# A change to a kernel

A Trainium2 kernel in raw Bass. Each change is traced through the code before it is run; then its result is given, and at the end why.

## The inputs

From the reference program:

~~~python
D_MODEL = 1024
BATCH = 1
SEQ = 512
DEPTH = 2
CHUNK = 64
D_MIX = D_MODEL
D_CONV = D_MIX // 2
D_POOL = D_MIX - D_CONV
CONV_HEADS = 8
CONV_WIDTH = 31
POOL_WINDOWS = (2, 4, 8, 16)
N_POOL_GROUPS = len(POOL_WINDOWS)
POOL_GROUP = D_POOL // N_POOL_GROUPS
D_IN = 2 * D_CONV + D_POOL
PEER_HEADS = 8
N_KEYS = 128
N_EXPERTS = N_KEYS * N_KEYS
D_KEY = 256
D_HALF = D_KEY // 2
PEER_TOPK = 16
PEER_BLOCK = 128
EPS = 1e-6
kernel_name = "hybrid_conv_pool_peer_encoder"
_drawn_inputs = setup_inputs
def setup_inputs(seed: int = 0) -> dict:
    key = jax.random.key(seed)
    ks = jax.random.split(key, 24)
    f32 = jnp.float32
    D = D_MODEL
    def nrm(k, shape, scale):
        return jax.random.normal(k, shape, f32) * scale
    return {
        "x": nrm(ks[0], (BATCH, SEQ, D), 1.0),
        "c": nrm(ks[1], (BATCH, D), 1.0),
        "w_ada": nrm(ks[2], (DEPTH, D, 6 * D), 0.5 * D ** -0.5),
        "b_ada": nrm(ks[3], (DEPTH, 6 * D), 0.02),
        "norm1_g": 1.0 + nrm(ks[4], (DEPTH, D), 0.05),
        "norm2_g": 1.0 + nrm(ks[5], (DEPTH, D), 0.05),
        "w_in": nrm(ks[6], (DEPTH, D, D_IN), D ** -0.5),
        "w_out": nrm(ks[7], (DEPTH, D_MIX, D), D_MIX ** -0.5),
        "conv_w": nrm(ks[8], (DEPTH, CONV_WIDTH, D_CONV), CONV_WIDTH ** -0.5),
        "conv_b": nrm(ks[9], (DEPTH, D_CONV), 0.02),
        "conv_ln_g": 1.0 + nrm(ks[10], (DEPTH, D_CONV), 0.05),
        "conv_ln_b": nrm(ks[11], (DEPTH, D_CONV), 0.02),
        "pool_w": nrm(ks[12], (DEPTH, N_POOL_GROUPS, POOL_GROUP, POOL_GROUP), POOL_GROUP ** -0.5),
        "pool_b": nrm(ks[13], (DEPTH, N_POOL_GROUPS, POOL_GROUP), 0.02),
        "pool_scale": 1.0 + nrm(ks[14], (DEPTH, D_POOL), 0.1),
        "peer_wq": nrm(ks[15], (DEPTH, D, PEER_HEADS * D_KEY), D ** -0.5),
        "peer_keys": nrm(ks[16], (DEPTH, PEER_HEADS, 2, N_KEYS, D_HALF), D_HALF ** -0.5),
        "peer_u": nrm(ks[17], (DEPTH, N_EXPERTS, D), D ** -0.5),
        "peer_v": nrm(ks[18], (DEPTH, N_EXPERTS, D), (PEER_HEADS * PEER_TOPK) ** -0.5),
        "final_g": 1.0 + nrm(ks[19], (D,), 0.05),
    }
def setup_inputs(seed=0):
    import zlib
    import numpy as np
    out = dict(_drawn_inputs(seed))
    spreads = {}
    factors = {'norm1_g': 3.355,
     'norm2_g': 8.0,
     'conv_b': 8.0,
     'conv_ln_g': 5.498,
     'conv_ln_b': 8.0,
     'pool_b': 8.0,
     'peer_wq': 2.858,
     'peer_keys': 2.828,
     'peer_u': 3.158,
     'peer_v': 2.842}
    for name, (base, spread) in spreads.items():
        noise = np.random.default_rng([zlib.crc32(name.encode()), seed]).standard_normal(out[name].shape)
        drawn = base * np.exp(spread * noise) if base else spread * noise
        out[name] = __import__('jax').numpy.asarray(drawn.astype(out[name].dtype))
    for name, factor in factors.items():
        out[name] = (out[name] * factor).astype(out[name].dtype)
    return out
~~~

## The kernel

This version passes the check below. Parts that the changes do not touch are left out, as marked.

~~~python
from contextlib import ExitStack
import concourse.bass as bass
from concourse import mybir
ALU = mybir.AluOpType
ACT = mybir.ActivationFunctionType
AX_X = mybir.AxisListType.X
F32 = mybir.dt.float32
F32R = mybir.dt.float32r
F16 = mybir.dt.float16
U32 = mybir.dt.uint32
I32 = mybir.dt.int32
P = 128
# ... lines 13 to 15 left out
COL_CONVB, COL_LNG, COL_LNB, COL_POOLB, COL_POOLS, COL_CONVW = 64, 68, 72, 76, 80, 84
def hybrid_encoder(nc, x_in, c_in, ada_t, win_t, wout_t, wq_t, u_t, v_t, keys_in, poolw_in, small_in,
                   finalg_in, ident_in, out):
    DEPTH, N_ADA = ada_t.shape[0], ada_t.shape[1]
    D = ada_t.shape[3]
    KC = D // P
    LAST = DEPTH - 1
    T = x_in.shape[2]
    N_WIN, N_WOUT, N_WQ, N_U, N_V = (w.shape[1] for w in (win_t, wout_t, wq_t, u_t, v_t))
    CONV = N_WIN // 3
    TAPS = 31
    WINDOWS = (2, 4, 8, 16)
    HEADS, TOPK = N_WQ // 2, 16
    SEGS = 2 * HEADS
    TT = T // P
    EPS = 1e-6
    RING = 4
# ... lines 33 to 36 left out
    ADDED = 5
# ... lines 38 to 40 left out
    EARLY_LATER = 4
    LATER_SLOTS = 4
    UPAD, ZPAD = TAPS - 1, max(WINDOWS)
    stages, base = {}, 0
    for name, n in (("win", N_WIN), ("wout", N_WOUT), ("wq", N_WQ), ("u", N_U), ("v", N_V)):
        assert n % RING == 0
        stages[name] = base
        base += n
    CHUNKS = base
# ... lines 50 to 60 stand in the diff
    PICKS = HEADS * TOPK
    GROUPS = P // EXTRA
    EXTRA_TURNS = PICKS // GROUPS
    TURNS = EXTRA_TURNS + PICKS
    ROWS = 4
    EARLY_ROWS = 12
    FETCHED = TURNS - EARLY_ROWS
    TOK = 8
    GTOK = 64
    GBLOCKS = TG // GTOK
    EARLY, LATE = RETRIEVING + 2 * RING, TG // TOK
    G_OF = [(GBLOCKS + 1) // 2, GBLOCKS // 2]
    EARLY_FROM = 12
    FULL_FROM = EARLY_FROM + EARLY_ROWS
    CELLS_AHEAD = 5
    assert ROWS == RING and EARLY_ROWS <= N_U - EARLY - LATE
# ... lines 77 to 83 stand in the diff
    g_dram = nc.dram_tensor("g_scratch", [GBLOCKS, P, N_U, GTOK], F32, kind="Internal").ap()
    ctx = ExitStack()
    with ctx:
# ... lines 87 to 101 left out
        u_pad = sb("u_pad", [P, CONV, UPAD + T])
        z_pad = sb("z_pad", [P, CONV, ZPAD + T])
        keys = sb("keys", [P, SEGS * P])
# ... lines 105 to 107 left out
        iota_b = sb("iota_b", [P, P], F16)
# ... lines 109 to 112 left out
        mod_sum = sb("mod_sum", [P, N_ADA])
# ... lines 114 to 119 left out
        def part(at, n):
            return scratch[:, at * T:(at + n) * T]
# ... lines 122 to 130 left out
        def tap(i):
            return part(8 + i // TT, 1)[:, i % TT * P:(i % TT + 1) * P] if i < TAPS else \
                part(31, 1)[:, (i - TAPS) * P:(i - TAPS + 1) * P]
        ada = part(16, 8).rearrange("p (s c) -> p s c", c=D)
        q_t = part(0, 16).rearrange("p (n t) -> p n t", t=T)
        ada_next = part(0, 2 * NEXT_SLOTS).rearrange("p (s c) -> p s c", c=D)
# ... lines 137 to 143 stand in the diff
        u_flat, z_flat = (t[:, :, :].rearrange("p c t -> p (c t)") for t in (u_pad, z_pad))
        own_rows = [u_flat[:, 0:D], u_flat[:, D:2 * D], z_flat[:, 0:D], part(24, 2)]
        own_i, own_e, own_g, own_w = (z_flat[:, D + n * TURNS:D + (n + 1) * TURNS] for n in range(4))
# ... lines 147 to 149 left out
        i1_t, i2_t, ghi_t, glo_t = (keys_h[:, n * T:n * T + TG] for n in range(4))
        iota_side = keys_h[:, 4 * T:4 * T + P * SIDE].rearrange("p (i j) -> p i j", j=SIDE)
        iota_rank = keys_h[:, 5 * T:5 * T + TOPK * TOPK].rearrange("p (i k) -> p i k", k=TOPK)
        keys_v = keys[:, :].rearrange("p (s k) -> p s k", k=P)
# ... lines 154 to 181 stand in the diff
        tile_used = [sem(f"tile_used{s}") for s in range(RING)]
        x_landed, const_landed, cond_landed = sem("x_landed"), sem("const_landed"), sem("cond_landed")
        small_landed, poolw_landed, keys_landed = sem("small_landed"), sem("poolw_landed"), sem("keys_landed")
# ... lines 185 to 193 left out
        next_landed = [sem(f"next_landed{s}") for s in range(NEXT_SLOTS)]
        next_used = [sem(f"next_used{s}") for s in range(NEXT_SLOTS)]
        later_landed = [sem(f"later_landed{s}") for s in range(LATER_SLOTS)]
        later_used = [sem(f"later_used{s}") for s in range(LATER_SLOTS)]
# ... lines 198 to 204 left out
        q_ready, score_product, score_ready = sem("q_ready"), sem("score_product"), sem("score_ready")
# ... lines 206 to 213 left out
        g_landed = [sem(f"g_landed{s}") for s in range(2)]
        w_step, v_high, w_ready = sem("w_step"), sem("v_high"), sem("w_ready")
# ... lines 216 to 234 left out
        def settle(eng):
            eng.nop(nofuse=True)
        block = ctx.enter_context(nc.Block())
        @block.sync
        def _(sp):
            sp.dma_start(x[:, :, :], x_in).then_inc(x_landed, 16)
            sp.dma_start(cond[:, :], c_in.to_broadcast([P, D])).then_inc(cond_landed, 16)
            sp.dma_start(finalg[:, :], finalg_in).then_inc(const_landed, 16)
            sp.dma_start(ident[:, :], ident_in).then_inc(const_landed, 16)
            with sp.Fori(0, ADA_FIRST // RING) as r:
                for s in range(RING):
                    sp.wait_ge(ada_used[s], r + 1)
                    sp.dma_start(ada[:, s, :], ada_t[0, RING * r + s]).then_inc(ada_landed[s], 16)
            def load_tile(l, src, i, first, n):
                sp.wait_ge(tile_used[n % RING], ROUNDS * l + first + (n // RING + 1))
                sp.dma_start(ring[:, n % RING, :], src[l, i]).then_inc(tile_landed[n % RING], 16)
            def load_later(n):
                sp.wait_ge(later_used[n % LATER_SLOTS], n // LATER_SLOTS + 1)
                sp.dma_start(later(n), ada_t[0, ADA_FIRST + n]).then_inc(later_landed[n % LATER_SLOTS], 16)
            with sp.Fori(0, DEPTH) as l:
# ... lines 255 to 263 left out
                with sp.If(l < 1):
                    sp.wait_ge(lo_ready_h, KC)
                    for n in range(EARLY_LATER, KC):
                        load_later(n)
                    for n in range(N_WOUT):
                        load_later(KC + 2 * n)
                        load_later(KC + 2 * n + 1)
                        if n < N_WOUT - RING:
# ... lines 272 to 290 stand in the diff
                def up_rounds(start, end):
                    with sp.Fori(start, end) as r:
# ... lines 293 to 301 stand in the diff
                        for half in range(2):
                            for s in range(RING):
                                load_next(q + 1, RING * half + s)
                            up_round(2 * q + (NEXT_FROM + half))
# ... lines 306 to 318 stand in the diff
                    sp.wait_ge(g_stored[b], 16 * G_OF[b] * l + 16 * G_OF[b] + 16)
# ... lines 320 to 335 stand in the diff
            sp.wait_ge(out_stored, 16 * KC)
        @block.tensor
        def _(pe):
# ... lines 339 to 346 left out
            def sum_square(n_norm, k):
                pe.wait_ge(squared, KC * n_norm + (k + 1))
                mm = sums(sq, k, k, KC - 1)
                if k == KC - 1:
                    mm.then_inc(summed, 1)
            def spread_roots(n_root):
                pe.wait_ge(roots_made, n_root + 1)
                for a in range(TT):
                    root_a = norm_tmp[:, 1, 2 * TT + a:2 * TT + a + 1]
                    mm = pe.matmul(bank[:, 1, a * P:(a + 1) * P], root_a.to_broadcast([P, P]), ident[:, :],
                                   start=True, stop=True)
                mm.then_inc(spread, 1)
            def first_two(l, stage, order, h_base):
# ... lines 360 to 370 left out
                for n in range(2):
                    for i, k in enumerate(order):
                        if n == 0:
                            pe.wait_ge(lo_ready_h, 3 * KC * l + h_base + (i + 1))
                        mm = pe.matmul(bank[:, 2 + n, :], w_hi[:, n, k * P:(k + 1) * P], h_lo[:, k, :],
# ... lines 376 to 419 left out
            with pe.Fori(0, DEPTH) as l:
# ... lines 421 to 429 left out
                for k in range(TAPS):
                    mm = pe.matmul(bank[:, 1, :], tap(k), u_pad[:, CONV - 1, k:k + T], start=(k == 0), stop=(k == TAPS - 1))
                mm.then_inc(conv_last, 1)
# ... lines 433 to 436 left out
                for i in range(SHARED):
                    k = TAPS - SHARED + i
                    mm = pe.matmul(bank[:, 2, :], tap(TAPS + i), u_pad[:, CONV - 2, k:k + T],
                                   start=(i == 0), stop=(i == SHARED - 1))
                mm.then_inc(conv_part, 1)
                for n, j in enumerate([0, 1, CONV - 1, CONV - 2]):
# ... lines 443 to 446 left out
                    mm = sums(conv_y, n, j, CONV - 1)
                mm.then_inc(ln_summed, 1)
                pool_half(l, 0)
                pe.wait_ge(centered, CONV * l + CONV)
                for j in range(CONV):
                    pe.wait_ge(ln_squared, CONV * l + (j + 1))
                    mm = sums(sq, j, j, CONV - 1)
                mm.then_inc(ln_summed, 1)
# ... lines 455 to 462 left out
                for n, k in enumerate([0] + list(range(ADDED + 1, KC))):
                    pe.wait_ge(squared, KC * (2 * l + 1) + (k + 1))
                    mm = sums(sq, n, k, KC - ADDED - 1)
# ... lines 466 to 489 stand in the diff
                        up_chunk(r, s)
                pe.wait_ge(gate_ready, l + 1)
                for n, src in enumerate((i1_f, i2_f, gate)):
                    for a in range(TT):
                        mm = pe.transpose(bank[:, 2 + n, a * P:(a + 1) * P], src[:, a, :], ident[:, :])
                mm.then_inc(turned, 1)
                for s in range(RING):
                    up_chunk(RETRIEVING // RING + 1, s)
                with pe.Fori(0, LATE // RING) as r:
                    for s in range(RING):
# ... lines 500 to 502 left out
                        pe.wait_ge(gate_copied, LATE * l + RING * r + s + 1)
                        for j in range(TOK):
# ... lines 505 to 511 stand in the diff
                        up_chunk(r, s)
                def down_chunk(r, s, first=False):
                    b = s % 2
                    wait_hi(pe, l, r, stages["v"] + s)
                    pe.wait_ge(w_ready, N_V * l + RING * r + (s + 1 + RING))
                    for k in list(range(2, KC)) + [0, 1]:
                        if first and k == 0:
                            pe.wait_ge(gelu_done, N_U * l + N_U + 2)
# ... lines 520 to 523 left out
                    for k in range(KC):
                        mm = pe.matmul(bank[:, k, 0:TD], w_lo[:, b, k * P:(k + 1) * P], v_hi[:, b, 0:TD],
                                       start=False, stop=False)
                    mm.then_inc(chunk_done, 1)
# ... lines 528 to 539 left out
                pe.wait_ge(w_ready, N_V * l + RING * r + (s + 1 + RING))
# ... lines 541 to 555 left out
        def _(act):
            def copy(to, of):
                return act.activation(to, of, ACT.Copy)
# ... lines 559 to 574 left out
            with act.Fori(0, DEPTH) as l:
# ... lines 576 to 606 left out
                for n in range(N_WIN):
# ... lines 608 to 618 left out
                    for i in range(PE_TAPS * n // (N_WIN - 1), min(PE_TAPS * (n + 1) // (N_WIN - 1), PE_TAPS)):
                        j, k = (CONV - 1, i) if i < TAPS else (CONV - 2, i - SHARED)
                        at = COL_CONVW + j * TAPS + k
                        act.activation(tap(i), ident[:, :], ACT.Copy, scale=small[:, at:at + 1]).then_inc(taps_made, 1)
# ... lines 623 to 637 left out
                def split_mix(j):
                    act.wait_ge(mix_a_ready, CONV * l + (j + 1))
                    copy(h_hi[:, j, :], mix[:, j, :]).then_inc(hi_ready_h, 1)
# ... lines 641 to 652 left out
                square(2 * l + 1, KC - 1)
                hi(0, stages["wout"] + N_WOUT + 1)
# ... lines 655 to 670 stand in the diff
                    act.wait_ge(gelu_done, N_U * l + RING * r + (s + 3))
                    act.dma_start(ga_dram[RING * r + s], norm_tmp[:, s, :]).then_inc(ga_stored[s], 16)
# ... lines 673 to 677 left out
                act.wait_ge(retrieved, TT * l + TT)
# ... lines 679 to 685 left out
                for g in range(GROUPS):
                    for own, of in zip((own_i, own_e, own_g), (extra_i, extra_e, extra_g)):
                        act.dma_start(own[g * EXTRA:(g + 1) * EXTRA, 0:EXTRA_TURNS],
                                      of[P - EXTRA:P, g * EXTRA_TURNS:(g + 1) * EXTRA_TURNS]).then_inc(own_spread, 16)
                def gate_block(pair, b):
                    for n in range(GCH):
# ... lines 692 to 695 left out
                        act.wait_ge(gate_product, LATE * l + 2 * GCH * pair + (GCH * b + n + 3))
                        if n == 0:
                            act.wait_ge(g_stored[b], 16 * G_OF[b] * l + 16 * pair + 16)
# ... lines 699 to 806 left out
        def _(dve):
# ... lines 808 to 830 left out
            def modulate_later(n):
                dve.wait_ge(later_landed[n % LATER_SLOTS], 16 * (n // LATER_SLOTS) + 16)
                dve.scalar_tensor_tensor(later(n), later(n), 1.0, cond[:, :], ALU.mult, ALU.mult,
                                         accum_out=mod_sum[:, ADA_FIRST + n:ADA_FIRST + n + 1])\
                   .then_inc(later_used[n % LATER_SLOTS], 1)
            def wait_later(n):
                for s in range(LATER_SLOTS):
                    dve.wait_ge(later_used[s], n // LATER_SLOTS + 1)
# ... lines 839 to 848 left out
            def count(ins):
                steps[0] += 1
                ins.then_inc(dve_step, 1)
            def rstd(l, n_root, width):
# ... lines 853 to 856 left out
                for a in range(TT):
                    cols = slice(a * P, (a + 1) * P)
                    ins = dve.scalar_tensor_tensor(norm_tmp[:, 2, cols], bank[:, 0, cols], 1.0 / width, ident[:, :],
# ... lines 860 to 866 left out
                dve.scalar_tensor_tensor(r, t, 1.5, r, ALU.add, ALU.mult).then_inc(roots_made, 1)
# ... lines 868 to 878 left out
            with dve.Fori(0, DEPTH) as l:
# ... lines 880 to 889 left out
                with dve.If(l < 1):
                    first_modulation(ADA_EARLY, ADA_FIRST // RING)
                dve.wait_ge(small_landed, 16 * l + 16)
# ... lines 893 to 899 stand in the diff
                def gains(which, col, gain):
                    dve.scalar_tensor_tensor(coef[:, which, :], mod[:, col:col + KC], 1.0, small[:, gain:gain + KC],
                                             ALU.add, ALU.mult).then_inc(coef_ready, 1)
# ... lines 903 to 923 left out
                dve.tensor_tensor(pool_bias[:, :], small[:, COL_POOLB:COL_POOLB + CONV],
                                  small[:, COL_POOLS:COL_POOLS + CONV], ALU.mult).then_inc(pool_bias_ready, 1)
# ... lines 926 to 988 left out
                for j in range(CONV):
                    dve.scalar_tensor_tensor(conv_y[:, j, :], bank[:, 0, :], -1.0 / (CONV * P), conv_y[:, j, :],
                                             ALU.mult, ALU.add).then_inc(centered, 1)
# ... lines 992 to 996 left out
                for j in range(CONV):
                    dve.tensor_tensor(conv_y[:, j, :], conv_y[:, j, :], r, ALU.mult).then_inc(normed, 1)
# ... lines 999 to 1003 left out
                for n in range(N_WOUT):
# ... lines 1005 to 1011 left out
                    dve.scalar_tensor_tensor(x[:, n, :], bank[:, 2 + n % 6, :], mod[:, 2 * KC + n:2 * KC + n + 1],
                                             x[:, n, :], ALU.mult, ALU.add).then_inc(x_new, 1)
# ... lines 1014 to 1019 left out
                with dve.If(l < 1):
                    modulate_later(3 * KC - 1)
                wait_later(3 * KC)
                add_bias(3 * KC, 2 * KC)
# ... lines 1024 to 1035 stand in the diff
                        count(make(s))
                    dve.wait_ge(dve_step, STEPS * l + (FIRST + steps[0]))
                    settle(dve)
                def top16(n, values, spare, v_of, i_of):
                    every(n, lambda s: dve.max(v_of(s)[:, 0:8], values(s)))
                    every(n, lambda s: dve.max_index(i_of(s)[:, 0:8], v_of(s)[:, 0:8], values(s)))
# ... lines 1042 to 1054 stand in the diff
                bj_v = bj.rearrange("p (s k) -> p s k", k=TOPK)
                nexts = [0]
                def next_modulation(n):
                    settle(dve)
# ... lines 1059 to 1077 stand in the diff
                                            v2[:, :, 1, :].unsqueeze(2).to_broadcast(wide), ALU.add))
                    link(dve.tensor_tensor(big_c[:, :, at:CANDS].rearrange("p h (i j) -> p h i j", j=NARROW),
                                           v2[:, :, 0, ROWS_WIDE:TOPK].unsqueeze(3).to_broadcast(narrow),
                                           v2[:, :, 1, 0:NARROW].unsqueeze(2).to_broadcast(narrow), ALU.add))
# ... lines 1082 to 1094 stand in the diff
                    link(dve.tensor_copy(jb_f, jb_u))
                    link(dve.scalar_tensor_tensor(ja_f, jb_f, float(ROWS_WIDE - at // NARROW), ja_f, ALU.add, ALU.max))
                    count(dve.tensor_copy(ranks_2[:, :, 0, :], heads(ja_f)))
                    link(dve.tensor_scalar(j_at, ja_f, float(NARROW), float(at - NARROW * ROWS_WIDE), ALU.mult, ALU.add))
                    link(dve.scalar_tensor_tensor(j_at, ja_f, float(WIDE), j_at, ALU.mult, ALU.min))
                    link(dve.tensor_tensor(ranks_2[:, :, 1, :], heads(j_f), heads(j_at), ALU.subtract))
# ... lines 1101 to 1107 stand in the diff
                                               ALU.add))
                        half //= 2
                    eq_2 = eq_4.rearrange("p (h e) i k -> p h e i k", e=2)
                    for e, to in enumerate((i1_f, i2_f)):
# ... lines 1112 to 1129 stand in the diff
                for row, cell in ((row_f, cell_f), (row_x, cell_x)):
                    ins = dve.tensor_scalar(cell, row, float(T), own_token[:, 0:1], ALU.mult, ALU.add)
# ... lines 1132 to 1150 left out
                with dve.Fori(0, LATE // RING) as r:
                    for s in range(RING):
# ... lines 1153 to 1157 left out
                        cols = bass.ds(RING * TOK * r + s * TOK, TOK)
                        shape = [P, TOK // SIDE, P, SIDE]
                        def along(of):
# ... lines 1161 to 1167 stand in the diff
                           .then_inc(hot_ready, 1)
                OF_SLOT = FETCHED // ROWS
                WEIGHED = 2 + OF_SLOT
                def weigh(n):
                    for s in range(ROWS):
                        dve.wait_ge(cells_landed[s], 16 * OF_SLOT * l + 16 * n + 16)
                    cols = bass.ds(ROWS * n + EARLY_ROWS, ROWS)
                    dve.tensor_tensor(own_w[:, cols], own_w[:, cols], own_g[:, cols], ALU.mult).then_inc(own_weighed, 1)
                def add(n, s, to):
# ... lines 1177 to 1179 left out
                    dve.scalar_tensor_tensor(to, own_rows[s], own_w[:, bass.ds(ROWS * n + (EARLY_ROWS + s), 1)], to,
                                             ALU.mult, ALU.add).then_inc(rows_used, 1)
# ... lines 1182 to 1198 left out
                           .then_inc(tile_used[s], 1)
                for b in range(2):
# ... lines 1201 to 1212 stand in the diff
                    dve.tensor_tensor(v_lo[:, b, 0:TD], ga_in[:, s, 0:TD], v_hi[:, b, 0:TD].bitcast(F32), ALU.subtract)\
                       .then_inc(w_ready, 1)
# ... lines 1215 to 1217 left out
                def step(r, s, own, last=False):
                    low_halves(r, s)
                    if not last:
# ... lines 1221 to 1230 stand in the diff
                    add(0 * l, s, own_x)
                def four_adds(r, s):
# ... lines 1233 to 1235 left out
                def five_adds(r, s):
                    four_adds(r + 0 * l, s)
                    if s == 1:
# ... lines 1239 to 1244 stand in the diff
                                if m % ROWS == 0:
# ... lines 1246 to 1259 stand in the diff
                dve.wait_ge(early_used, EARLY_ROWS * l + EARLY_ROWS)
                dve.wait_ge(rows_used, FETCHED * l + FETCHED + ROWS)
                dve.nop().then_inc(own_done, 1)
                for k in range(KC):
                    dve.wait_ge(down_done, KC * l + (k + 1))
                    dve.scalar_tensor_tensor(x[:, k, :], bank[:, k, :], mod[:, 5 * KC + k:5 * KC + k + 1],
                                             x[:, k, :], ALU.mult, ALU.add).then_inc(x_new, 1)
# ... lines 1267 to 1270 left out
def kernel(**inputs):
# ... lines 1272 to 1275 left out
    D = inputs["w_ada"].shape[1]
    KC = D // P
# ... lines 1278 to 1293 left out
        "wq_t": tiles(a["peer_wq"]),
# ... lines 1295 to 1315 left out
~~~

## The check

Each version is built for the chip and then run in the instruction-level simulator with its race detector on. The run must end, and the outputs must be finite and agree with the reference within bounds. A version can fail by a data race, a semaphore race, a deadlock, NaN or inf, wrong values, a read of memory that it has not written, or a refusal by the build. The simulator fills memory that was never written with NaN and refuses most reads of bytes that still belong to an earlier tile.

## Change 1, to the kernel above

~~~diff
--- before.py
+++ after.py
@@ -50,11 +50,13 @@
     ROUNDS = CHUNKS // RING
     NEXT_SLOTS = 8
     NEXT_FROM = 3
-    NEXT_ROUNDS = (N_ADA - NEXT_SLOTS) // RING
+    OWN_ADA = KC
+    N_NEXT = OWN_ADA + N_ADA
+    NEXT_ROUNDS = (N_NEXT - NEXT_SLOTS) // RING
     ADA_FIRST = 2 * KC
-    LATER = N_ADA - ADA_FIRST
+    LATER = N_ADA - ADA_FIRST - OWN_ADA
     ADA_EARLY = 2
-    RETRIEVING = 14 * N_U // 32
+    RETRIEVING = 10 * N_U // 32
     EXTRA = 16
     TG = T - P
     TD = TG - EXTRA
@@ -77,7 +79,7 @@
     assert RING * (FULL_FROM - 1) + 5 * (N_V // RING - FULL_FROM) == FETCHED
     GCH = GTOK // TOK
     PER_BANK = 512 // P
-    SIDE = 4
+    SIDE = 2
     WIDE, NARROW, ROWS_WIDE = 16, 4, 3
     CANDS = ROWS_WIDE * WIDE + (TOPK - ROWS_WIDE) * NARROW
     ga_dram = nc.dram_tensor("ga_scratch", [N_U, P, T], F32, kind="Internal").ap()
@@ -137,7 +139,8 @@
         scores = part(16, 16).rearrange("p (a s k) -> p a s k", a=TT, s=SEGS)
         g_out = part(0, 32).rearrange("p (b i t) -> p b i t", b=2, t=GTOK)
         ga_in = part(0, RING)[:, 0:RING * TG].rearrange("p (s t) -> p s t", t=TG)
-        g_in = part(RING, RING)[:, 0:RING * TG].rearrange("p (s b t) -> p s b t", s=2, b=GBLOCKS)
+        g_in = [of.rearrange("p (b c t) -> p b c t", b=GBLOCKS, t=GTOK)
+                for of in (part(RING, RING)[:, 0:RING * TG], keys[:, 0:RING * TG])]
         own_x, own_y = part(26, 2), part(28, 2)
         v_rows = v_t.rearrange("l e p d -> (l e p) d")
         ga_cells = ga_dram.rearrange("e p t -> (e p t)").unsqueeze(1)
@@ -154,28 +157,22 @@
         hf = h[:, :, :].rearrange("p c t -> p (c t)")
         i1_f, i2_f, gate = (hf[:, n * T:(n + 1) * T].rearrange("p (a m) -> p a m", a=TT) for n in range(3))
         early_rows = [hf[:, n * D:(n + 1) * D] for n in range(4)] + [part(8 + 2 * n, 2) for n in range(8)]
-        rest = hf[:, 3 * T:8 * T]
-        vals = rest[:, 0:256].rearrange("p (s k) -> p s k", k=TOPK)
-        idx_u = rest[:, 256:512].bitcast(U32).rearrange("p (s k) -> p s k", k=TOPK)
-        idx_h = rest[:, 512:640].bitcast(F16).rearrange("p (s k) -> p s k", k=TOPK)
-        ranks = rest[:, 640:768].bitcast(F16).rearrange("p (s k) -> p s k", k=TOPK)
-        best = rest[:, 768:896].rearrange("p (s k) -> p s k", k=TOPK)
-        bj = rest[:, 896:1024].bitcast(U32)
-        ja_u = rest[:, 1024:1152].bitcast(U32)
-        jb_u = rest[:, 1152:1280].bitcast(U32)
-        ja_f, jb_f = rest[:, 1280:1408], rest[:, 1408:1536]
-        j_f, j_at = rest[:, 1664:1792], rest[:, 1792:1920]
-        gsum = rest[:, 1536:1536 + TT * HEADS]
-        ginv = rest[:, 1600:1600 + TT * HEADS]
-        big = u_pad[:, :, :].rearrange("p c t -> p (c t)")[:, 0:SEGS * P]
+        vals = hf[:, 3 * T:5 * T].rearrange("p (s a k) -> p s a k", a=TT, k=TOPK)
+        idx_u = hf[:, 5 * T:7 * T].bitcast(U32).rearrange("p (s a k) -> p s a k", a=TT, k=TOPK)
+        best = hf[:, 7 * T:7 * T + P].rearrange("p (s k) -> p s k", k=TOPK)
+        bj, ja_u, jb_u = (hf[:, 7 * T + n * P:7 * T + (n + 1) * P].bitcast(U32) for n in range(1, 4))
+        u_all = u_pad[:, :, :].rearrange("p c t -> p (c t)")
+        rest = u_all[:, 2 * T:4 * T]
+        idx_h, ranks = (rest[:, n * P:(n + 1) * P].bitcast(F16).rearrange("p (s k) -> p s k", k=TOPK) for n in range(2))
+        ja_f, jb_f, j_f, j_at = (rest[:, n * P:(n + 1) * P] for n in range(2, 6))
+        gsum, ginv = (rest[:, 6 * P + n * TT * HEADS:6 * P + (n + 1) * TT * HEADS] for n in range(2))
+        big = u_all[:, 0:2 * T]
         big2 = z_pad[:, :, :].rearrange("p c t -> p (c t)")[:, 0:SEGS * P]
         def later(n):
             s = n % LATER_SLOTS
-            if EARLY_LATER <= n < 3 * KC:
-                return hf[:, s * D:(s + 1) * D]
-            return part((0 if n < EARLY_LATER else 16) + 2 * s, 2)
+            return hf[:, s * D:(s + 1) * D] if n >= EARLY_LATER else part(2 * s, 2)
         hb = hf.bitcast(F16)
-        hot2 = hb[:, 0:2 * TOK * P].rearrange("p (b g i j) -> p b g i j", b=2, i=P, j=SIDE)
+        hot2 = hb[:, 0:2 * TOK * P].rearrange("p (b j i) -> p b j i", b=2, i=P)
         hot1 = hb[:, 2 * TOK * P:6 * TOK * P].rearrange("p (b q g i j) -> p b q g i j", b=2, q=2, i=P, j=SIDE)
         bank = ctx.enter_context(nc.psum_tensor("bank", [P, 8, 512], F32))
         tile_landed = [sem(f"tile_landed{s}") for s in range(RING)]
@@ -272,19 +269,20 @@
                             load_tile(l, wout_t, n + RING, 0, stages["wout"] + n + RING)
                         else:
                             load_tile(l, wq_t, n + RING - N_WOUT, 0, stages["wq"] + n + RING - N_WOUT)
-                    for n in range(KC):
-                        load_later(3 * KC + n)
-                        load_tile(l, wq_t, n + RING, 0, stages["wq"] + n + RING)
                 with sp.Else():
                     for n in range(RING, N_WOUT):
                         load_tile(l, wout_t, n, 0, stages["wout"] + n)
-                    for n in range(RING + KC):
+                    for n in range(RING):
                         load_tile(l, wq_t, n, 0, stages["wq"] + n)
-                for n in range(RING + KC, N_WQ):
+                for n in range(RING, N_WQ):
                     load_tile(l, wq_t, n, 0, stages["wq"] + n)
                 def load_next(turn, s):
-                    sp.wait_ge(next_used[s], N_ADA // NEXT_SLOTS * l + turn + 1)
-                    sp.dma_start(ada_next[:, s, :], ada_t[(l + 1) % DEPTH, NEXT_SLOTS * turn + s]).then_inc(next_landed[s], 16)
+                    sp.wait_ge(next_used[s], N_NEXT // NEXT_SLOTS * l + turn + 1)
+                    sp.dma_start(ada_next[:, s, :], ada_t[(l + 1) % DEPTH, NEXT_SLOTS * (turn - 1) + s])\
+                      .then_inc(next_landed[s], 16)
+                def load_own(s):
+                    sp.wait_ge(next_used[s], N_NEXT // NEXT_SLOTS * l + 1)
+                    sp.dma_start(ada_next[:, s, :], ada_t[l, N_ADA - OWN_ADA + s]).then_inc(next_landed[s], 16)
                 def up_round(r):
                     for s in range(RING):
                         load_tile(l, u_t, RING * r + s, r, stages["u"] + s)
@@ -293,9 +291,9 @@
                         up_round(r)
                 up_rounds(0, 1)
                 with sp.If(l < LAST):
-                    sp.wait_ge(score_ready, 4 * TT * l + 4 * TT)
+                    sp.wait_ge(score_ready, SEGS * l + SEGS)
                     for s in range(NEXT_SLOTS):
-                        load_next(0 * l, s)
+                        load_own(s)
                     settle(sp)
                     up_rounds(1, NEXT_FROM)
                     with sp.Fori(0, NEXT_ROUNDS // 2) as q:
@@ -306,13 +304,14 @@
                 with sp.Else():
                     up_rounds(1, NEXT_FROM + NEXT_ROUNDS)
                 up_rounds(NEXT_FROM + NEXT_ROUNDS, N_U // RING)
-                def load_back(first, n):
-                    c, slot = RING * first + n, n % RING
-                    sp.wait_ge(w_ready, N_V * l + RING * first + (n + 1))
-                    if n % 2:
-                        pair = n // 2 % 2
-                        sp.dma_start(g_in[:, pair, :, :], g_dram[:, :, bass.ds(RING * first + (n - 1), 2), :]
-                                     .rearrange("b p c t -> p b (c t)")).then_inc(g_landed[pair], 16)
+                def load_back(pair, n):
+                    c, slot = 2 * RING * pair + n, n % RING
+                    sp.wait_ge(w_ready, N_V * l + 2 * RING * pair + (n + 1))
+                    if n % RING == 0:
+                        four = n // RING % 2
+                        sp.dma_start(g_in[four].rearrange("p b c t -> p b (c t)"),
+                                     g_dram[:, :, bass.ds(2 * RING * pair + n, RING), :]
+                                     .rearrange("b p c t -> p b (c t)")).then_inc(g_landed[four], 16)
                     sp.dma_start(ga_in[:, slot, :], ga_dram[c][:, 0:TG]).then_inc(ga_landed[slot], 16)
                 load_tile(l, v_t, 0, 0, stages["v"])
                 for b in range(2):
@@ -320,16 +319,20 @@
                 for s in range(RING):
                     sp.wait_ge(ga_stored[s], 16 * (N_U // RING) * l + 16 * (N_U // RING - 2) + 16)
                 for n in range(RING):
-                    load_back(0, n)
+                    load_back(0 * l, n)
                 for s in range(1, RING):
                     load_tile(l, v_t, s, 0, stages["v"] + s)
                 for s in range(RING):
                     sp.wait_ge(ga_stored[s], 16 * (N_U // RING) * l + 16 * (N_U // RING) + 16)
                 settle(sp)
-                with sp.Fori(0, N_V // RING - 1) as r:
-                    for s in range(RING):
-                        load_back(r, s + RING)
-                        load_tile(l, v_t, RING * r + (RING + s), r, stages["v"] + RING + s)
+                def load_round(pair, half):
+                    for s in range(half * RING, (half + 1) * RING):
+                        load_back(pair, s)
+                        load_tile(l, v_t, 2 * RING * pair + s, 2 * pair, stages["v"] + s)
+                load_round(0 * l, 1)
+                with sp.Fori(1, N_V // (2 * RING)) as pair:
+                    for half in range(2):
+                        load_round(pair, half)
             for k in range(KC):
                 sp.wait_ge(out_ready, k + 1)
                 sp.dma_start(out[:, k, :], h[:, k, :]).then_inc(out_stored, 16)
@@ -466,24 +469,26 @@
                 mm.then_inc(summed, 1)
                 spread_roots(ROOTS * l + 2)
                 first_two(l, stages["wq"], IN_ORDER, 2 * KC)
+                def score(s):
+                    pe.wait_ge(q_ready, N_WQ * l + (s + 1))
+                    if s >= 2:
+                        pe.wait_ge(score_ready, SEGS * l + (s - 1))
+                    for a in range(TT):
+                        mm = pe.matmul(bank[:, s % 2, a * P:(a + 1) * P], q_t[:, s, a * P:(a + 1) * P], keys_v[:, s, :],
+                                       start=True, stop=True)
+                    mm.then_inc(score_product, 1)
+                pe.wait_ge(keys_landed, 16 * l + 16)
                 for n in range(2, N_WQ):
                     if n >= 6:
                         pe.wait_ge(q_ready, N_WQ * l + (n - 6 + 1))
                     product(l, 0, stages["wq"] + n, bank[:, 2 + n % 6, :])
-                pe.wait_ge(q_ready, N_WQ * l + N_WQ)
-                pe.wait_ge(keys_landed, 16 * l + 16)
-                for a in range(TT):
-                    if a >= 2:
-                        pe.wait_ge(score_ready, 4 * TT * l + 4 * (a - 1))
-                    for s in range(SEGS):
-                        mm = pe.matmul(bank[:, 4 * (a % 2) + s // 4, (s % 4) * P:(s % 4 + 1) * P],
-                                       q_t[:, s, a * P:(a + 1) * P], keys_v[:, s, :], start=True, stop=True)
-                        if s % 4 == 3:
-                            mm.then_inc(score_product, 1)
+                    score(n - 2)
+                score(N_WQ - 2)
+                score(N_WQ - 1)
                 def up_chunk(r, s):
                     pe.wait_ge(gelu_done, N_U * l + RING * r + s + 1)
                     product(l, r, stages["u"] + s, bank[:, s % 2, :])
-                pe.wait_ge(score_ready, 4 * TT * l + 4 * TT)
+                pe.wait_ge(score_ready, SEGS * l + SEGS)
                 settle(pe)
                 with pe.Fori(0, RETRIEVING // RING + 1) as r:
                     for s in range(RING):
@@ -505,7 +510,7 @@
                             to = bank[:, 2 + 2 * b + j // PER_BANK, (j % PER_BANK) * P:(j % PER_BANK + 1) * P]
                             g, i = j // SIDE, j % SIDE
                             for q in range(2):
-                                mm = pe.matmul(to, hot2[:, b, g, :, i], hot1[:, b, q, g, :, i], start=(q == 0), stop=(q == 1))
+                                mm = pe.matmul(to, hot2[:, b, j, :], hot1[:, b, q, g, :, i], start=(q == 0), stop=(q == 1))
                         mm.then_inc(gate_product, 1)
                 with pe.Fori((EARLY + LATE) // RING, N_U // RING) as r:
                     for s in range(RING):
@@ -655,16 +660,16 @@
                 root(ROOTS * l + 2)
                 act.wait_ge(coef_ready, 2 * l + 2)
                 shift_hi(2 * l + 1, 3 * KC)
+                def copy_score(s):
+                    act.wait_ge(score_product, SEGS * l + (s + 1))
+                    copy(scores[:, :, s, :], bank[:, s % 2, :].rearrange("p (a k) -> p a k", k=P)).then_inc(score_ready, 1)
                 for n in range(N_WQ):
                     hi(0, stages["wq"] + n + 2)
                     copy(q_t[:, n, :], bank[:, 2 + n % 6, :]).then_inc(q_ready, 1)
-                for s in range(LATER_SLOTS):
-                    act.wait_ge(later_used[s], LATER // LATER_SLOTS + 1)
-                for a in range(TT):
-                    for b in range(4):
-                        act.wait_ge(score_product, 4 * TT * l + (4 * a + b + 1))
-                        copy(scores[:, a, 4 * b:4 * b + 4, :],
-                             bank[:, 4 * (a % 2) + b, :].rearrange("p (s k) -> p s k", k=P)).then_inc(score_ready, 1)
+                    if n >= 3:
+                        copy_score(n - 3)
+                for s in range(N_WQ - 3, N_WQ):
+                    copy_score(s)
                 def gelu(r, s):
                     act.wait_ge(ga_stored[s], 16 * (N_U // RING) * l + 16 * r + 16)
                     act.activation(norm_tmp[:, s, :], bank[:, s % 2, :], ACT.Gelu).then_inc(gelu_done, 1)
@@ -893,7 +898,7 @@
                 for s in range(RING):
                     dve.wait_ge(ada_used[s], ADA_FIRST // RING + 1)
                 for s in range(NEXT_SLOTS):
-                    dve.wait_ge(next_used[s], N_ADA // NEXT_SLOTS * l + 1)
+                    dve.wait_ge(next_used[s], N_NEXT // NEXT_SLOTS * l + 1)
                 def add_bias(first, n):
                     link(dve.scalar_tensor_tensor(mod[:, first:first + n], mod_sum[:, first:first + n], 1.0,
                                                   small[:, COL_BADA + first:COL_BADA + first + n], ALU.mult, ALU.add))
@@ -1024,12 +1029,6 @@
                 gains(1, 4 * KC, COL_NORM2)
                 scale(ROOTS * l + 2, coef[:, 1, :], scaled)
                 lo_h(2 * l + 1, 2 * KC, 3 * KC)
-                with dve.If(l < 1):
-                    for n in range(KC):
-                        modulate_later(3 * KC + n)
-                wait_later(LATER)
-                add_bias(5 * KC, KC)
-                dve.wait_ge(q_ready, N_WQ * l + N_WQ)
                 dve.wait_ge(lo_ready_h, 3 * KC * l + 3 * KC)
                 def every(n, make):
                     for s in range(n):
@@ -1042,13 +1041,21 @@
                     every(n, lambda s: dve.match_replace(spare(s), v_of(s)[:, 0:8], values(s), LOWEST))
                     every(n, lambda s: dve.max(v_of(s)[:, 8:16], spare(s)))
                     every(n, lambda s: dve.max_index(i_of(s)[:, 8:16], v_of(s)[:, 8:16], spare(s)))
-                big_s = big.rearrange("p (s k) -> p s k", k=P)
+                PAIR = 2 * TT
+                big_s = big[:, 0:PAIR * P].rearrange("p (s k) -> p s k", k=P)
+                for pair in range(SEGS // 2):
+                    def seg(n):
+                        return 2 * pair + n // TT, n % TT
+                    dve.wait_ge(score_ready, SEGS * l + (2 * pair + 2))
+                    settle(dve)
+                    top16(PAIR, lambda n: scores[:, seg(n)[1], seg(n)[0], :], lambda n: big_s[:, n, :],
+                          lambda n: vals[:, seg(n)[0], seg(n)[1], :], lambda n: idx_u[:, seg(n)[0], seg(n)[1], :])
                 big_c = big[:, 0:HEADS * CANDS].rearrange("p (s k) -> p s k", k=CANDS)
                 eq_4 = big2.bitcast(F16)[:, 0:SEGS * TOPK * TOPK].rearrange("p (s i k) -> p s i k", i=TOPK, k=TOPK)
                 shape4 = [P, SEGS, TOPK, TOPK]
                 wide = [P, HEADS, ROWS_WIDE, WIDE]
                 narrow = [P, HEADS, TOPK - ROWS_WIDE, NARROW]
-                v2 = vals.rearrange("p (h e) k -> p h e k", e=2)
+                v2_all = vals.rearrange("p (h e) a k -> p h e a k", e=2)
                 ranks_2 = ranks.rearrange("p (h e) k -> p h e k", e=2)
                 def heads(of):
                     return of.rearrange("p (h k) -> p h k", k=TOPK)
@@ -1059,19 +1066,21 @@
                     with dve.If(l < LAST):
                         for m in range(nexts[0], nexts[0] + n):
                             slot, turn = m % NEXT_SLOTS, m // NEXT_SLOTS
-                            dve.wait_ge(next_landed[slot], 16 * (N_ADA // NEXT_SLOTS) * l + 16 * turn + 16)
+                            to = (m - OWN_ADA) % N_ADA
+                            dve.wait_ge(next_landed[slot], 16 * (N_NEXT // NEXT_SLOTS) * l + 16 * turn + 16)
                             dve.scalar_tensor_tensor(ada_next[:, slot, :], ada_next[:, slot, :], 1.0, cond[:, :],
-                                                     ALU.mult, ALU.mult, accum_out=mod_sum[:, m:m + 1])\
+                                                     ALU.mult, ALU.mult, accum_out=mod_sum[:, to:to + 1])\
                                .then_inc(next_used[slot], 1)
                     nexts[0] += n
+                    if nexts[0] - n < OWN_ADA <= nexts[0]:
+                        with dve.If(l < LAST):
+                            for slot in range(OWN_ADA):
+                                dve.wait_ge(next_used[slot], N_NEXT // NEXT_SLOTS * l + 2)
+                        add_bias(5 * KC, KC)
                 for a in range(TT):
-                    dve.wait_ge(score_ready, 4 * TT * l + 4 * (a + 1))
-                    settle(dve)
-                    sc_a = scores[:, a, :, :]
-                    sc_c = sc_a.rearrange("p s k -> p (s k)")[:, 0:HEADS * CANDS].rearrange("p (s k) -> p s k", k=CANDS)
-                    top16(SEGS, lambda s: sc_a[:, s, :], lambda s: big_s[:, s, :], lambda s: vals[:, s, :],
-                          lambda s: idx_u[:, s, :])
-                    next_modulation(4 if a < TT - 1 else 3)
+                    sc_c = scores[:, a, :, :].rearrange("p s k -> p (s k)")[:, 0:HEADS * CANDS]\
+                        .rearrange("p (s k) -> p s k", k=CANDS)
+                    v2 = v2_all[:, :, :, a, :]
                     at = ROWS_WIDE * WIDE
                     count(dve.tensor_tensor(big_c[:, :, 0:at].rearrange("p h (i j) -> p h i j", j=WIDE),
                                             v2[:, :, 0, 0:ROWS_WIDE].unsqueeze(3).to_broadcast(wide),
@@ -1082,13 +1091,13 @@
                     settle(dve)
                     top16(HEADS, lambda s: big_c[:, s, :], lambda s: sc_c[:, s, :], lambda s: best[:, s, :],
                           lambda s: bj_v[:, s, :])
-                    next_modulation(3 if a < TT - 1 else 2)
+                    next_modulation(5)
                     if a == 0:
-                        dve.wait_ge(score_ready, 4 * TT * l + 4 * TT)
+                        dve.wait_ge(score_ready, SEGS * l + SEGS)
                         count(dve.tensor_copy(iota_rank, iota_b[:, 0:TOPK].unsqueeze(2).to_broadcast([P, TOPK, TOPK])))
                     count(dve.tensor_scalar(ja_u, bj, 4, None, ALU.logical_shift_right))
                     count(dve.tensor_scalar(jb_u, bj, 2, None, ALU.logical_shift_right))
-                    count(dve.tensor_copy(idx_h[:, :, :], idx_u[:, :, :]))
+                    count(dve.tensor_copy(idx_h[:, :, :], idx_u[:, :, a, :]))
                     count(dve.tensor_copy(j_f, bj))
                     dve.wait_ge(dve_step, STEPS * l + (FIRST + steps[0] - 2))
                     count(dve.tensor_copy(ja_f, ja_u))
@@ -1101,7 +1110,7 @@
                     link(dve.tensor_tensor(eq_4, ranks.unsqueeze(2).to_broadcast(shape4),
                                            iota_rank.unsqueeze(1).to_broadcast(shape4), ALU.is_equal))
                     link(dve.tensor_tensor(eq_4, eq_4, idx_h.unsqueeze(3).to_broadcast(shape4), ALU.mult))
-                    next_modulation(3 if a < TT - 1 else 2)
+                    next_modulation(5)
                     half = TOPK // 2
                     while half > 1:
                         link(dve.tensor_tensor(eq_4[:, :, 0:half, :], eq_4[:, :, 0:half, :], eq_4[:, :, half:2 * half, :],
@@ -1112,18 +1121,18 @@
                         ins = dve.tensor_tensor(heads(to[:, a, :]), eq_2[:, :, e, 0, :], eq_2[:, :, e, 1, :], ALU.add)
                         count(ins)
                     dve.wait_ge(dve_step, STEPS * l + (FIRST + steps[0]))
-                    next_modulation(3 if a < TT - 1 else 2)
+                    next_modulation(4)
                     dve.tensor_tensor(gate[:, a, :].rearrange("p (h k) -> p h k", k=TOPK), best[:, :, :],
                                       best[:, :, 0:1].to_broadcast([P, HEADS, TOPK]), ALU.subtract).then_inc(retrieved, 1)
                     dve.wait_ge(retrieved, TT * l + (a + 1))
-                assert nexts[0] == N_ADA, nexts
+                assert nexts[0] == N_NEXT, nexts
                 dve.wait_ge(exp_done, l + 1)
                 gate_v = gate.rearrange("p a (h k) -> p (a h) k", k=TOPK)
                 link(dve.tensor_reduce(gsum, gate_v, AX_X, ALU.add))
                 link(dve.reciprocal(ginv, gsum))
                 dve.tensor_tensor(gate_v, gate_v, ginv.unsqueeze(2).to_broadcast([P, TT * HEADS, TOPK]), ALU.mult)\
                    .then_inc(gate_ready, 1)
-                row_f, row_x, cell_f, cell_x = (rest[:, 512 + n * PICKS:512 + (n + 1) * PICKS] for n in range(4))
+                row_f, row_x, cell_f, cell_x = (rest[:, n * PICKS:(n + 1) * PICKS] for n in range(4))
                 for row, a in ((row_f, TT - 1), (row_x, TT - 2)):
                     ins = dve.scalar_tensor_tensor(row, i1_f[:, a, :], float(P), i2_f[:, a, :], ALU.mult, ALU.add)
                 link(ins)
@@ -1161,7 +1170,8 @@
                             return of[:, cols].rearrange("p (g j) -> p g j", j=SIDE).unsqueeze(2).to_broadcast(shape)
                         table = iota_side.unsqueeze(1).to_broadcast(shape)
                         dve.tensor_tensor(hot1[:, b, 1, :, :, :], table, along(i1_t), ALU.is_equal).then_inc(hot_step, 1)
-                        dve.tensor_tensor(hot2[:, b, :, :, :], table, along(i2_t), ALU.is_equal)
+                        dve.tensor_tensor(hot2[:, b, :, :], iota_b[:, :].unsqueeze(1).to_broadcast([P, TOK, P]),
+                                          i2_t[:, cols].unsqueeze(2).to_broadcast([P, TOK, P]), ALU.is_equal)
                         dve.wait_ge(hot_step, LATE * l + RING * r + s + 1)
                         dve.tensor_tensor(hot1[:, b, 0, :, :, :], hot1[:, b, 1, :, :, :], along(ghi_t), ALU.mult)
                         dve.tensor_tensor(hot1[:, b, 1, :, :, :], hot1[:, b, 1, :, :, :], along(glo_t), ALU.mult)\
@@ -1201,12 +1211,17 @@
                     dve.wait_ge(g_stored[b], 16 * G_OF[b] * l + 16 * G_OF[b] + 16)
                 for to in (own_x, own_y):
                     dve.memset(to, 0.0).then_inc(own_weighed, 1)
+                turn = {}
+                def where(r, s):
+                    pair, half = turn[0]
+                    at = RING * half + s
+                    return (pair, at) if at < 2 * RING else (pair + 1, at - 2 * RING)
                 def weights(r, s):
                     dve.wait_ge(ga_landed[s % RING], 16 * (N_V // RING) * l + 16 * r + (16 * (s // RING) + 16))
-                    dve.wait_ge(g_landed[s // 2 % 2], 16 * (N_V // RING) * l + 16 * r + (16 * (s // RING) + 16))
+                    pair, at = where(r, s)
+                    dve.wait_ge(g_landed[at // RING], 16 * (N_V // (2 * RING)) * l + 16 * pair + 16)
                     ga = ga_in[:, s % RING, :].rearrange("p (b t) -> p b t", t=GTOK)
-                    dve.tensor_tensor(ga, ga, g_in[:, s // 2 % 2, :, s % 2 * GTOK:(s % 2 + 1) * GTOK], ALU.mult)\
-                       .then_inc(w_step, 1)
+                    dve.tensor_tensor(ga, ga, g_in[at // RING][:, :, at % RING, :], ALU.mult).then_inc(w_step, 1)
                 def low_halves(r, s):
                     b = s % 2
                     dve.wait_ge(v_high, N_V * l + RING * r + (s + 1))
@@ -1221,10 +1236,14 @@
                         weights(r, s + 1)
                     if own:
                         own(r, s)
+                def one_round(pair, half, own, last=False):
+                    turn[0] = (pair, half)
+                    for s in range(RING):
+                        step(2 * pair + half, s, own, last and s == RING - 1)
                 def rounds(start, end, own):
-                    with dve.Fori(start, end) as r:
-                        for s in range(RING):
-                            step(r, s, own)
+                    with dve.Fori(start // 2, end // 2) as pair:
+                        for half in range(2):
+                            one_round(pair, half, own)
                 def extra_tokens(r, s):
                     if s == 0:
                         weigh(0 * l)
@@ -1239,6 +1258,7 @@
                         add_early(r - EARLY_FROM)
                 def four_rounds(q, last=False):
                     for c in range(4 * RING):
+                        turn[0] = (2 * q + (FULL_FROM // 2 + c // (2 * RING)), c // RING % 2)
                         def some_adds(r, s):
                             for m in range(5 * c // 4, 5 * (c + 1) // 4):
                                 n = 5 * q + (FULL_FROM - 1 + m // ROWS)
@@ -1246,14 +1266,13 @@
                                     weigh(n)
                                 add(n, m % ROWS, own_y)
                         step(4 * q + (FULL_FROM + c // RING), c % RING, some_adds, last and c == 4 * RING - 1)
+                turn[0] = (0 * l, 0)
                 weights(0, 0)
-                rounds(0, 1, None)
-                for s in range(RING):
-                    step(1, s, extra_tokens)
+                one_round(0 * l, 0, None)
+                one_round(0 * l, 1, extra_tokens)
                 rounds(2, EARLY_FROM, four_adds)
                 for r in range(EARLY_FROM, FULL_FROM):
-                    for s in range(RING):
-                        step(r, s, five_adds)
+                    one_round(r // 2 + 0 * l, r % 2, five_adds)
                 FOURS = (N_V // RING - FULL_FROM) // 4
                 for q in range(FOURS):
                     four_rounds(q + 0 * l, q == FOURS - 1)
~~~

### Trace

1. Diff inventory.
 - Constants: `N_NEXT` = 8+48 = 56, `NEXT_ROUNDS` 10 → 12, `LATER` 32 → 24, `RETRIEVING` 56 → 40, so `EARLY` 64 → 48. `SIDE` 4 → 2.
 - `g_in` becomes two four-chunk buffers, in `part(4,4)` and `keys`.
 - `vals`, `idx_u`, `best`, `bj` are laid out anew in `hf`. Other temporaries move to `u_all[:, 1024:2048]`. `later` uses `hf` from load number 4 on. `hot2` becomes `[b, j, i]`.
 - SP: the fourth group of later loads goes; `load_own` is added; `load_next` shifts by one turn; `load_back` takes pairs.
 - PE: scores are made per segment in banks 0 and 1, between wq products.
 - ACT: `copy_score`, `score_ready` 16 per layer, now one per segment.
 - DVE: `add_bias(5 * KC, KC)` moves; top16 runs per pair; 56 modulations; `hot2` comes from `iota_b`; `where`, `one_round`.

2. Sizes. D=1024, KC=8, T=512, TT=4, N_WQ=16, N_U=N_V=128, N_ADA=48, TG=384. `LATE` = 384/8 = 48, and `EARLY_ROWS` 12 <= 128-48-48 = 32. Each `g_in` holds 4*384 = 1536 words = 6 blocks * 4 chunks * 64. `keys` holds 2048. `vals` takes 16*4*16 = 1024 words = 2T, `idx_u` the same, `best` plus three U32 fields end at 8T. These fit.

3. Can the interleaved scores cycle? PE at n runs product n, then `score(n - 2)`, waiting `q_ready` n-1 and `score_ready` n-3. ACT at iteration n-2 copies q n-2, giving `q_ready` n-1; its `hi` needs a tile two ahead and product n-2. At n=4: `q_ready` 3, `score_ready` 1. `copy_score(0)` runs at ACT iteration 3, which needs product 3, already issued ahead of `score(2)`. At n=15: `score_ready` 12, which is `copy_score(11)` at ACT iteration 14, needing product 14. The tail scores 14 and 15 need copies 12 and 13, in order after q 15. No cycle. Banks 0 and 1 alternate and each reuse waits for its copy two segments back; products stay in banks 2 to 7. Closed.

4. Is `scores` read before it is written? Pair p waits `SEGS * l + (2 * pair + 2)`, meaning segments 0 to 2p+1, and reads just those two. Closed. `ada_next` overlays `q_t` in parts 0 to 15; SP waits for all 16 `score_ready` before `load_own`. The copies follow the matmuls that read `q_t`, so that overlay closes too.

5. Modulation counts. Per a: 5+5+4 = 14, times 4 = 56 = `N_NEXT`, so the assert holds. Column `(m - 8) % 48`: m=0..7 gives 40..47, m=8 gives 0, m=55 gives 47. Own sums are consumed by `add_bias(5 * KC, KC)` after m=9, behind the `next_used` waits of 7*l+2. `next_used` starts one high (the first turn waits for 1), turn t waits for t+1, and layer 1 waits for 8 uses: 7 turns plus the start. The counts match.

6. When is each turn loaded? In layer 0, SP issues turn 0 by `load_own`, then `up_rounds(1, 3)`, then for q=0..5 and half 0, 1: `load_next(q + 1, RING * half + s)` followed by `up_round(2 * q + (NEXT_FROM + half))`.
 - q=0: turn 1 slots 0..3, round 3; turn 1 slots 4..7, round 4.
 - q=3: turn 4, rounds 9 and 10.
 - q=5: turn 6 slots 0..3, round 13; turn 6 slots 4..7, round 14.
 Thus the last four loads, m=52..55, stand behind every `load_tile` of rounds 12 and 13 in SP's program.

7. Who needs m=52..55? At a=3, `next_modulation(4)` covers m=52..55 and waits `next_landed[4..7]` for turn 6, 16*6+16 = 112. Only after it comes the `.then_inc(retrieved, 1)` for a=3, then `exp_done`, then `gate_ready`. So `gate_ready` 1 in layer 0 needs SP to have passed round 13.

8. How far can SP go without `gate_ready`? `load_tile` waits `tile_used[n % RING]` at `ROUNDS * l + first + (n // RING + 1)`. With stages["u"] = 12+8+16 = 36, round r waits 10+r; allowing for the starting increment that is a use of the slot's round r-1 tile. Round 13 therefore needs the round 12 tiles, u chunks 48..51, split and released.
 PE runs `with pe.Fori(0, RETRIEVING // RING + 1)` = rounds 0..10, chunks 0..43, then stands at `pe.wait_ge(gate_ready, l + 1)`. Round 11 and everything later follow that wait.

9. Can splitting run ahead of PE to chunk 51? The release of chunk 51 would be eight chunks past 43, the last one PE consumes. The printed low half `w_lo[:, b, ...]` with `b = s % 2` has two slots, and the visible `hi(..., n + 2)` calls run two ahead. With two slots the low halves can reach about chunk 45 before PE must finish chunk 44. The round 12 load at slot 2 would need chunk 46 used, so SP stops in round 12. The exact split lines for u are left out, yet a two-slot buffer cannot carry eight unconsumed chunks.

10. Could ACT relieve this? ACT's later work follows `act.wait_ge(retrieved, TT * l + TT)`, itself behind m=55. PE's stop at `gate_ready` does not depend on ACT's left-out lines anyway.

11. Does the same count close for the starting version? There turn 5 was last, its half 1 before round 12 and after round 11, needing round 10 used. PE ran `Fori(0, 15)`, rounds 0..14, before `gate_ready`. A margin of four rounds existed. Now the need has risen from round 10 to round 12 while PE's supply fell from round 14 to round 10. Short by two rounds: the cycle is real.

12. The cycle written out: DVE waits `next_landed[4]` >= 112 (in fact already `next_landed[0]` for turn 6, m=48, which stands behind round 12). SP waits `tile_used` for a u tile of round 12. That tile's release needs PE to consume chunk 44 or later. PE waits `gate_ready`, which DVE sets only after the modulations. Nothing outside breaks it. m=48 and 49 fall in a=3's second call (m=47..51), so DVE stops there first.

13. Remaining places. `hot2[:, b, j, :]` holds [i] per token, with `iota_b` compared against `i2_t`; `hot1` still uses g=j//2, i=j%2. The values agree. `g_in` with pair indices: r=0, s=7 lands at pair 0 buffer 1; `at` 8 goes to pair+1 buffer 0; the wait is 16*(pair+1). `load_back` at n=4 loads chunks 4..7 after `w_ready` n+1. Consistent. `g_in[1]` over `keys` holds the i1/ghi tables only until the gate blocks are done; SP waits `g_stored` first. `row_f` and the cells now lie in `u_all[:, 1024:1536]`, under `own_rows[1]`; the order against the fetches is left out. All this is later than the stop.

14. Weighing. The deadlock in layer 0 retrieval follows from printed program order on SP, PE and DVE, on every schedule, with only the split depth unseen. The possible race on the moved cells comes after it. Forecast: the run hangs in the first layer with SP on a tile slot, PE on `gate_ready` and DVE on `next_landed`.

Verdict before the run: it deadlocks (chance of passing: 6 in 100).

### Result

The version deadlocked.

~~~text
DeadlockException: Deadlock detected!
simulate(): machine quiescent with 11 timeline(s) still parked — deadlock:
  Core 0: ACT waits for DVE, DVE waits for SP, SP waits for PL, PL waits for ACT.
  The program has branches, so an instruction said to be still to come may never run.
  Core 0: ACT is stuck at I-4416 (Activation, kernel.py:684): retrieved (Sem190) is 3 and must be >= 4. DVE I-9631 (TensorTensor, kernel.py:1125) adds 1 on each pass of its loop, and DVE is stuck in that loop at I-10072; 3 more instructions would add to it.
  Core 0: DVE is stuck at I-10072 (TensorScalarPtr, kernel.py:1071): next_landed4 (Sem142) is 80 and must be >= 96. SP I-524 (DMACopy, kernel.py:285) adds 16 on each pass of its loop, and SP is stuck in that loop at I-12763; 1 more instruction would add to it.
  Core 0: SP is stuck at I-12763 (FusedRegOps, just before kernel.py:247): tile_used2 (Sem106) is 20 and must be >= 21. PL I-5290 (TensorTensor, kernel.py:76
~~~

## Trying a fix

Step 12 names the stops of DVE and SP, one round late: `next_landed4` at 80 lacks turn 5 (m=44), queued behind round 11, where `tile_used2` needs 21, a use of chunk 42. PL, cut in the message, waits for ACT, held by `retrieved` 3. Every `load_next` must precede round 11.

~~~diff
--- before.py
+++ after.py
@@ -298,11 +298,10 @@
                     up_rounds(1, NEXT_FROM)
                     with sp.Fori(0, NEXT_ROUNDS // 2) as q:
-                        for half in range(2):
-                            for s in range(RING):
-                                load_next(q + 1, RING * half + s)
-                            up_round(2 * q + (NEXT_FROM + half))
+                        for s in range(NEXT_SLOTS):
+                            load_next(q + 1, s)
+                        up_round(q + NEXT_FROM)
                 with sp.Else():
-                    up_rounds(1, NEXT_FROM + NEXT_ROUNDS)
-                up_rounds(NEXT_FROM + NEXT_ROUNDS, N_U // RING)
+                    up_rounds(1, NEXT_FROM + NEXT_ROUNDS // 2)
+                up_rounds(NEXT_FROM + NEXT_ROUNDS // 2, N_U // RING)
                 def load_back(pair, n):
                     c, slot = 2 * RING * pair + n, n % RING
~~~

Each turn of eight now precedes one round, so turn 6 is issued before round 8 and needs only tiles through chunk 27 released. Rounds 3 to 8 plus 9 to 31 still load every u tile once in either branch. Tiles now wait longer on `next_used`, but DVE's retrieval reads no u tile, so likely no new cycle arises. The main risk is a later fault in parts that the stop hid: `g_in` over `keys`, or the moved cells under `own_rows`. Chance of passing: 74 in 100.

The patched version passed the check.

The pass shows that the stop is gone; the patched version was not run on a chip. The patch cures the fault by ordering alone and keeps `RETRIEVING` at 40. It gives up four loads per round: each of rounds 3 to 8 now stands behind eight loads and their `next_used` waits. "Every `load_next` must precede round 11" holds only at that `RETRIEVING`; raising it would likely serve too, at the cost of part of the change.

## Why change 1 failed

The rule is the code's own: a load that DVE needs before its last `retrieved` may stand in SP's queue only behind tile loads whose `tile_used` waits can be met before then. Before the change the last group stood behind round 11, which needed chunk 43, while `RETRIEVING` at 56 likely let ACT split up to chunk 57. At 40 the splits likely end at chunk 41. The Trainium skill's page on debugging hangs names unsatisfiable semaphore waits as a cause of hangs, so a chip would hang too.

The trace in hindsight. The forecast of a deadlock in layer 0 was right, but the cycle was closed through the wrong engine. Steps 6 and 7 decided it: modulation loads behind u rounds, `retrieved` behind the loads.

Step 8, "chunks 0..43, then stands at": `up_chunk` 42 needs `gelu_done` 43; starting at 2, 40 gelus likely give 42, so PE stops inside round 10.
Step 9, "SP stops in round 12": it is round 11. Its "about chunk 45" is too far as well, since the splits likely end at chunk 41. The step rested on left-out split lines.
Step 10 dismissed ACT, which is in the reported cycle.
Step 11, "Short by two rounds": splits likely reach chunk 41 and m=52..55 need chunk 51, so it is ten chunks.
Step 12, "m=48": DVE stops at m=44, in a=3's first call (m=42..46). Its round 12 tile and its chunk 44 are wrong too: they are round 11, slot 2, and chunk 42.
Step 14, "follows from printed program order on SP, PE and DVE": the reported cycle runs through PL and ACT, whose split lines are left out, and PE likely stops before it reaches `gate_ready`.

Step 13's doubt about the moved cells: the patched version keeps that layout and passed.

To carry over. When a change adds prefetches to a queue shared with ring tiles, or shortens the work done before a wait, compute for each prefetch the last tile release it stands behind, and compare that with what the engines that release the tiles can release before a wait that needs the prefetch.
